# A change to a kernel

A Trainium2 kernel in raw Bass. Each change is traced through the code before it is run; then its result is given, and at the end why.

## The inputs

From the reference program:

~~~python
D_MODEL = 1024
BATCH = 1
SEQ = 256
DEPTH = 2
M_HEADS = 4
M_HEAD_DIM = 256
M_WIDTH = M_HEADS * M_HEAD_DIM
M_CHUNK = 128
CONV_WIDTH = 5
ATT_SLOTS = 8
ATT_HEAD_DIM = 64
ATT_PATTERNS = ((128, 1), (512, 4), (2048, 16))
N_PATTERNS = 3
ATT_HEADS = ATT_SLOTS * N_PATTERNS
ATT_WIDTH = ATT_HEADS * ATT_HEAD_DIM
ATT_OUT = ATT_SLOTS * ATT_HEAD_DIM
D_FF = -(-8 * D_MODEL // (3 * 256)) * 256
DN_ALPHA = (2 * DEPTH) ** 0.25
DN_BETA = (8 * DEPTH) ** -0.25
LN_EPS = 1e-5
NEG = -1e30
IN_SECTIONS = (2 * M_WIDTH, M_WIDTH, M_WIDTH, 4 * M_HEADS, 3 * ATT_WIDTH, 2 * D_MODEL)
N_IN = sum(IN_SECTIONS)
CTX_LEN = 256
GRID_W = 64
N_MIXERS = 4
MLP_HIDDEN = 4 * D_MODEL
N_MOD = 6
NORM_EPS = 1e-6
NEG_INF = -1e30
ATTN_HEADS = 16
ATTN_KV_HEADS = 4
ATTN_GROUP = ATTN_HEADS // ATTN_KV_HEADS
HEAD_DIM = D_MODEL // ATTN_HEADS
WINDOW = 128
ATTN_BLOCK = 128
ROPE_BASE = 10000.0
ROPE_AXIS_DIM = HEAD_DIM // 2
ROPE_FREQS = ROPE_AXIS_DIM // 2
GLA_HEADS = 4
GLA_VAL_DIM = D_MODEL
def setup_inputs(seed=0):
    out = dict(first_inputs(seed))
    for name, value in second_inputs(seed + 1).items():
        if name != "x":
            out[name + "_2"] = value
    return out
def setup_inputs(seed=0):
    import zlib
    import numpy as np
    out = dict(_drawn_inputs(seed))
    spreads = {}
    factors = {'conv_w': 5.326,
     'conv_b': 58.199,
     'gn_w': 8.0,
     'b_ada': 5.21,
     'g_pre_mix_2': 4.575,
     'g_post_mix_2': 6.206,
     'g_pre_mlp_2': 6.005,
     'g_post_mlp_2': 6.824,
     'attn_sink_2': 8.0,
     'gla_gate_bias_2': 3.632,
     'gla_g_norm_2': 40.021}
    for name, (base, spread) in spreads.items():
        noise = np.random.default_rng([zlib.crc32(name.encode()), seed]).standard_normal(out[name].shape)
        drawn = base * np.exp(spread * noise) if base else spread * noise
        out[name] = jnp.asarray(drawn.astype(out[name].dtype))
    for name, factor in factors.items():
        out[name] = (out[name] * factor).astype(out[name].dtype)
    return out
~~~

## The kernel

This version passes the check below. Parts that the changes do not touch are left out, as marked.

~~~python
import concourse.bass as bass
import concourse.mybir as mybir
import numpy as np
from contextlib import ExitStack
F32 = mybir.dt.float32
ALU = mybir.AluOpType
ACT = mybir.ActivationFunctionType
AX = mybir.AxisListType
P = 128
D = 1024
KD = D // P
T = 256
NT = T // P
DEPTH = 2
PW = 512
LN_EPS = 1e-5
RMS_EPS = 1e-6
# ... lines 18 to 59 left out
    for half in range(2):
# ... lines 61 to 63 left out
HEADS, KV, HD = 16, 4, 64
WINDOW, GRID_W, ROPE_BASE = 128, 64, 10000.0
G_HEADS, G_DK, G_DV, G_CHUNK, G_TAU = 4, 128, 256, 64, 16.0
# ... lines 67 to 77 left out
def second_constants():
# ... lines 79 to 81 left out
    first = (i % 32) < 16
# ... lines 83 to 91 left out
    attn = [rot, np.cos(ang), np.sin(ang), band]
    k, q = i[:, None], i[None, :]
    same = (k // G_CHUNK) == (q // G_CHUNK)
    gla = [same & (k <= q), (k // G_CHUNK) < (q // G_CHUNK), same & (k >= q), (k // G_CHUNK) > (q // G_CHUNK)]
# ... lines 96 to 102 left out
def first_constants():
    i = np.arange(P)
    ident = np.eye(P)
# ... lines 106 to 114 left out
    for tt in range(NT):
        rows = tc[tt * P:tt * P + P]
        for g, (win, dil) in enumerate(PATTERNS):
# ... lines 118 to 120 left out
            first = (0, T, T + P)[g]
# ... lines 122 to 126 left out
    at, out = 0, {}
# ... lines 128 to 133 left out
M, ARENA = memory([("RING", RING * KH * PW), ("ADAW", ADA_SLOTS * 2 * CK), ("JUNK", CK), ("CROW", 3 * CK),
# ... lines 135 to 148 left out
        self.engine, self.marks, self.count, self.phase_now = engine, marks, 0, ""
    def step(self, name=None):
        self.count += 1
        if name is not None:
            self.marks[Progress.phase, self.engine, name] = self.count
        return 1
    def drained(self, key):
        if key is None:
            return self.step()
        self.marks[Progress.phase, "drainer", key] = self.engine
        return self.step(key + " drained")
    def at(self, name):
        return self.marks.get((Progress.phase, self.engine, name), 1)
    def start(self, phase):
        self.over()
        Progress.phase, self.count, self.phase_now = phase, 0, phase
# ... lines 165 to 169 left out
def program(nc, a, out, marks):
    with ExitStack() as ctx:
# ... lines 172 to 176 left out
        rows1_in, rows2_in = sem("rows1_in"), sem("rows2_in")
# ... lines 178 to 187 left out
        PE, AC, DV = (Progress(n, marks) for n in ("pe", "act", "dve"))
        def area(start, *shape):
            n = int(np.prod(shape))
            v = arena[:, start:start + n]
            if len(shape) == 1:
                return v
            names = "abcd"[:len(shape)]
            return v.rearrange(f"p ({' '.join(names)}) -> p {' '.join(names)}", **dict(zip(names, shape)))
# ... lines 196 to 200 left out
        ident, ones, upper, lower = (cst[:, P * i:P * i + P] for i in range(4))
# ... lines 202 to 207 left out
        grow = area(M["GROW"], 2, D)
        H = area(M["H"], NT, D)
# ... lines 210 to 227 left out
        VA = area(M["VA"], NT, A_WIDTH)
        ctx_early = area(M["VA"], NT, D)
# ... lines 230 to 242 left out
        W = M["WORK"]
# ... lines 244 to 266 left out
        X = area(M2["X"], 4, D)
        sm = M2["SM2"]
        sink8 = area(sm, HEADS)
        ssq = area(sm + 16, 2, 4)
        aux1 = area(sm + 28, 4)
        roots = area(sm + 192, 2, 4)
        rst = area(sm + 200, 2, 4)
        xsq = area(sm + 208, 4)
        mean_sq, newton2 = area(sm + 212, 2), area(sm + 214, 2)
# ... lines 276 to 279 left out
        G0 = M2["GT2"]
# ... lines 281 to 288 left out
        csq = area(W, D)
# ... lines 290 to 327 left out
        def norm_places(tag):
            return aux({"attn": G0 + 12288, "gla": G0, "attn mlp": M2["UT2"], "gla mlp": M2["UT2"]}[tag])
        def tile(key):
            return banks[marks.get((Progress.phase, "bank", key), 0)]
        block = ctx.enter_context(nc.Block())
        @block.tensor
        def _(pe):
# ... lines 335 to 369 left out
            def release(w):
                st["free"] += -(-len(w) // KH)
            def drained(key, stage=None):
                stage = stage or Progress.phase
                who = marks.get((stage, "drainer", key))
                if who == "act":
                    pe.wait_ge(act_of[stage], AC.of(stage, key + " drained"))
                if who == "dve":
                    pe.wait_ge(dve_of[stage], DV.of(stage, key + " drained"))
# ... lines 379 to 678 left out
            def normed_transposes(tag, dg, tiles, over, stage=None):
                for tt in tiles:
                    pe.wait_ge(dve_of[stage or Progress.phase], DV.of(stage or Progress.phase, f"dg {tag} {tt}"))
                    for h in range(2):
                        key = f"{tag} {tt} {h}"
                        ps = open_tile(key, marks.get((stage or Progress.phase, "bank", f"{over} {h} {tt}")) if over else None)
                        for e in range(4):
                            ft = 4 * h + e
                            mm(ps[:, e * P:e * P + P], X[:, tt, ft * P:ft * P + P], dg[:, tt, :], done=key if e == 3 else None)
# ... lines 688 to 738 left out
                ps = open_tile("V" + key)
# ... lines 740 to 826 left out
            def mixed(p, tt, ks, w):
                key = f"mix {p} {tt}"
                if ks[0] == 0:
                    out_tiles[p, tt] = open_tile(key)
                    st["held"].add(marks[Progress.phase, "bank", key])
# ... lines 832 to 839 left out
            w_o = {}
            for t in range(8):
# ... lines 842 to 846 left out
                elif t == 6:
                    w_o[0] = panel()
                    mixed(0, 0, range(4), w_o[0])
                    mixed(0, 1, range(4), w_o[0])
                else:
                    for tt in range(2):
                        mixed(0, tt, range(4, 5), w_o[0])
                    mixed(0, 2, range(5), w_o[0])
# ... lines 855 to 859 left out
            for tt in range(3):
                mixed(0, tt, range(5, 6), w_o[0])
            mixed(0, 3, range(6), w_o[0])
            turned_probs(7)
            for tt in range(4):
                mixed(0, tt, range(6, 7), w_o[0])
            values(7)
            w_o[1] = panel()
            mixed(1, 0, range(7), w_o[1])
            for tt in range(4):
                mixed(0, tt, range(7, 8), w_o[0])
            release(w_o[0])
# ... lines 872 to 880 stand in the diff
                    gate_row("g2", adac[:, 5, :])
                    gate_row("g2x", adacx[:, 5, :])
            mlp("mlp", 4, attn_extra)
            PE.start("gla")
            pe_done, act_done, dve_done = pe_of["gla"], act_of["gla"], dve_of["gla"]
            normed_transposes("next", dg_next, range(2), "mlp out", "attn")
            evicted("next", range(2))
            def gz_(h):
# ... lines 889 to 895 left out
            for n in range(2):
                feature_tiles(f"GG {n}", w, n, UT2[:, :, :T])
                if n == 0:
                    normed_transposes("next", dg_next, range(2, 4), None, "attn")
# ... lines 900 to 906 left out
            release(w)
            for p in range(2):
# ... lines 909 to 913 left out
                release(w)
# ... lines 915 to 935 left out
            for h in range(G_HEADS):
# ... lines 937 to 975 left out
                if h + 1 < G_HEADS:
                    gq(h + 1)
                    if h + 2 == G_HEADS:
                        release(wq)
# ... lines 980 to 992 left out
            release(wg)
# ... lines 994 to 996 left out
            out_projection("mix", gOT, 2)
            normed_transposes("Y", norm_places("gla")[1], range(2), "mix")
            evicted("Y", range(2))
# ... lines 1000 to 1005 left out
        def _(act):
            def func(out, x, f, **kw):
                return nc.scalar.activation(out, x, f, **kw)
            def drain(key, out, f=ACT.Copy):
                return nc.scalar.activation(out, tile(key)[:, :out.free_size()], f)
            def modulated(tag, i):
                act.wait_ge(pe_done, PE.at(f"{tag} {i} full"))
                ps = tile(f"{tag} {i}")
                for j in range(2):
                    ft = 2 * i + j
                    func(UT[:, ft, :], ps[:, j * T:j * T + T], ACT.Identity, scale=colA[:, ft:ft + 1],
                        bias=colB[:, ft:ft + 1]).then_inc(
                        act_done, AC.drained(f"{tag} {i}" if j else None))
            def gate_row(key, x):
                for half in range(2):
                    act.wait_ge(pe_done, PE.at(f"{key} {half} full"))
                    drain(f"{key} {half}", grow[:, x, PW * half:PW * half + PW]).then_inc(
# ... lines 1023 to 1029 stand in the diff
            def context_modulated(j):
                act.wait_ge(pe_done, PE.at(f"C {j} full"))
                ps = tile(f"C {j}")
                for e in range(2):
                    ft = 2 * j + e
                    func(UT2[:, ft, T:], ps[:, e * T:e * T + T], ACT.Identity, scale=colX[:, 1, ft:ft + 1],
                        bias=adacx[:, 0, ft:ft + 1]).then_inc(act_done, AC.drained(f"C {j}" if e else None))
            def root_of(name, tt):
                act.wait_ge(dve_done, DV.at(f"{name} moments {tt}"))
                func(rstd[:, tt:tt + 1], mv[:, tt, 1:2], ACT.Sqrt, bias=LN_EPS).then_inc(act_done, AC.step(f"{name} root {tt}"))
            def tile_modulated(tag, tt, hs):
                for h in hs:
                    act.wait_ge(pe_done, PE.at(f"{tag} {tt} {h} full"))
                    ps = tile(f"{tag} {tt} {h}")
                    for e in range(4):
                        ft = 4 * h + e
                        func(UT[:, ft, tt * P:tt * P + P], ps[:, e * P:e * P + P], ACT.Identity, scale=colA[:, ft:ft + 1],
                            bias=colB[:, ft:ft + 1]).then_inc(act_done, AC.drained(f"{tag} {tt} {h}" if e == 3 else None))
            def root(name):
                act.wait_ge(dve_done, DV.at(name + " moments"))
                func(rstd[:, :], mv[:, :, 1], ACT.Sqrt, bias=LN_EPS).then_inc(act_done, AC.step(name + " root"))
            def act_mini(h, s):
                if s == 0:
                    act.wait_ge(dve_done, DV.at(f"negmax {h}"))
                    for j in range(4):
                        func(Am[:, j // 2, j % 2, :], Am[:, j // 2, j % 2, :], ACT.Exp, bias=small[:, 1, j:j + 1]).then_inc(
                            act_done, AC.step())
                    func(small[:, 3, :], small[:, 2, :], ACT.Exp, scale=-1.0).then_inc(act_done, AC.step(f"exp {h}"))
# ... lines 1058 to 1063 left out
                elif s == 2:
                    root(f"head {h}")
# ... lines 1066 to 1071 left out
            for l in range(DEPTH):
# ... lines 1073 to 1075 left out
                if l == 0:
                    act.wait_ge(c_in[0], 16)
                    func(csig[0], crow[:, 0, :D], ACT.Sigmoid).then_inc(act_done, AC.step("sigmoid 0"))
                    root("x")
# ... lines 1080 to 1135 left out
                def exponentials_of(u):
                    for n in (2 * u, 2 * u + 1):
                        act.wait_ge(dve_done, DV.at(f"slot negmax {n}"))
                        for tt in range(NT):
                            func(SC[n % 2][:, tt, :], SC[n % 2][:, tt, :], ACT.Exp, scale=A_DIM ** -0.5,
                                bias=att[:, n % 2, 1, tt:tt + 1], accum_out=att[:, n % 2, 2, tt:tt + 1]).then_inc(
# ... lines 1142 to 1184 left out
                for b in range(2):
                    for n in range(2, 4):
                        act.wait_ge(dve_done, DV.at(f"mix {n - 2}"))
# ... lines 1188 to 1196 left out
                act.dma_start(ctx_early, a["ctx"].rearrange("(t p) n -> p t n", p=P)).then_inc(params_in, 16)
# ... lines 1198 to 1206 left out
                if l == DEPTH - 1:
# ... lines 1208 to 1211 left out
                    act.wait_ge(dve_done, DV.at("colX X"))
                    for j in range(4):
                        context_modulated(j)
                for tt in range(NT):
                    root_of("ln2", tt)
            def flat(x):
                return x.rearrange("p a b -> p (a b)")
            def squares(tag, at, tt, half):
                act.wait_ge(pe_done, PE.at(f"{tag} {half} {tt} full"))
# ... lines 1221 to 1231 stand in the diff
            def norm_roots(tag, at, tiles_, after, evict=None):
# ... lines 1233 to 1239 stand in the diff
                    func(roots[:, 0, tt:tt + 1], ssq[:, 1, tt:tt + 1], ACT.Sqrt, scale=1.0 / D, bias=aux1[:, tt:tt + 1]).then_inc(
                        act_done, AC.step(f"{tag} root {tt}"))
                    if after:
                        act.wait_ge(dve_done, DV.at(f"{tag} x {tt}"))
                        x_root(after, at, tt)
                    if evict and tt:
                        evict(tt - 1)
                if evict:
                    evict(tiles_ - 1)
            def modulated2(tag, tt, sec):
                act.wait_ge(pe_done, PE.at(f"{tag} {tt} 0 full"))
                ps = tile(f"{tag} {tt} 0")
                for ft in range(4):
                    func(UT2[:, ft, tt * P:tt * P + P], ps[:, ft * P:ft * P + P], ACT.Identity,
                        scale=colX[:, tt // 2, ft:ft + 1], bias=(adacx if tt >= 2 else adac)[:, sec, ft:ft + 1]).then_inc(
                        act_done, AC.drained(f"{tag} {tt} 0" if ft == 3 else None))
            def mlp(tag, tiles_, extra):
                hid = GT2 if tiles_ == 4 else GT2n
                per = 4 // tiles_
                for j in range(MT // per):
                    act.wait_ge(pe_done, PE.at(f"{tag} in {j} full"))
                    ps = tile(f"{tag} in {j}")
                    x = hid[:, per * j:per * j + per, :].rearrange("p a b -> p (a b)")
                    func(x, ps[:, :], ACT.Relu).then_inc(act_done, AC.drained(f"{tag} in {j}"))
                    act.wait_ge(act_done, AC.count)
                    func(x, x, ACT.Square).then_inc(act_done, AC.step(f"{tag} hidden" if j == MT // per - 1 else None))
                    extra(j)
            AC.start("attn")
            pe_done, act_done, dve_done = pe_of["attn"], act_of["attn"], dve_of["attn"]
            last = f"layer {DEPTH - 1}"
# ... lines 1270 to 1276 stand in the diff
            for tt, h in ((0, 0), (0, 1), (1, 0)):
                act.wait_ge(pe_done, PE.at(f"X {tt} {h} full"))
                ps = tile(f"X {tt} {h}")
                for e in range(4):
                    ft = 4 * h + e
                    func(UT2[:, ft, tt * P:tt * P + P], ps[:, e * P:e * P + P], ACT.Identity, scale=colX[:, 0, ft:ft + 1],
                        bias=adac[:, 0, ft:ft + 1]).then_inc(act_done, AC.drained(f"X {tt} {h}" if e == 3 else None))
            def keys_values(key, t0):
# ... lines 1285 to 1287 left out
                act.wait_ge(pe_done, PE.at(f"V{key} full"))
                drain("V" + key, flat(VT[:, t0 // P:t0 // P + 2, :])).then_inc(act_done, AC.drained("V" + key))
            keys_values("C", T)
            for tt in range(2):
                func(X[:, 2 + tt, :], ctx_early[:, tt, :], ACT.Copy).then_inc(act_done, AC.step())
# ... lines 1293 to 1298 left out
            def latent_exps(t, e):
# ... lines 1300 to 1302 left out
                for tt in range(2):
                    func(lat[:, tt, :], lat[:, tt, :], ACT.Exp, scale=HD ** -0.5, bias=st_[:, 1, tt:tt + 1],
                        accum_out=st_[:, 2, tt:tt + 1]).then_inc(act_done, AC.step())
                n = 8 * (t // 4) + 4 * e + t % 4
                func(st_[:, 3, :], st_[:, 1, :], ACT.Exp, bias=sinks[:, n:n + 1]).then_inc(act_done, AC.step(f"hexp {t} {e}"))
            def context_exps(t, e):
# ... lines 1309 to 1313 left out
                for tt in range(2):
                    func(con[:, tt, :], ps[:, tt * T:tt * T + T], ACT.Exp, scale=HD ** -0.5,
                        bias=st_[:, 1, 2 + tt:3 + tt], accum_out=st_[:, 2, 2 + tt:3 + tt]).then_inc(
# ... lines 1317 to 1455 left out
        def _(dve):
            V = nc.vector
            st = {"ada": 0}
            def tt_(out, x, y, op):
                return V.tensor_tensor(out, x, y, op)
            def ts(out, x, s1, s2, op0, op1=None):
                return V.tensor_scalar(out, x, s1, s2, op0, op1) if op1 is not None else V.tensor_scalar(out, x, s1, None, op0)
            def stt(out, x, s, y, op0, op1, **kw):
                return V.scalar_tensor_tensor(out=out, in0=x, scalar=s, in1=y, op0=op0, op1=op1, **kw)
            def ada(q, n, conds, cols=(0, 1)):
# ... lines 1466 to 1468 left out
                if cols[-1] == 1:
                    dve.wait_ge(dve_done, DV.count)
                    dve.sem_inc(ada_free, 1)
            def products(w, q, conds, cols=(0, 1)):
                for c in cols:
                    for i, (tag, at) in enumerate(conds):
# ... lines 1475 to 1480 left out
                        stt(w[:, c, :] if last else junk, w[:, c, :], 1.0, crow[:, at, :], ALU.mult, ALU.mult,
                            accum_out=dst).then_inc(dve_done, DV.step(f"{tag} {q}"))
            def columns(tag, sec, at=None):
                c = slice(0, KD) if at is None else slice(2 * at, 2 * at + 2)
# ... lines 1485 to 1487 left out
                ts(colT[:, c], adac[:, sec + 1, c], 1.0, None, ALU.add).then_inc(dve_done, DV.step())
                dve.wait_ge(dve_done, DV.count)
                tt_(colA[:, c], colT[:, c], g, ALU.mult).then_inc(dve_done, DV.step())
                tt_(colB[:, c], colT[:, c], b, ALU.mult).then_inc(dve_done, DV.step())
                dve.wait_ge(dve_done, DV.count)
                tt_(colB[:, c], colB[:, c], adac[:, sec, c], ALU.add).then_inc(
                    dve_done, DV.step(f"cols {tag}" if at is None else f"cols {tag} {at}"))
            def modulated(tag, i):
                dve.wait_ge(pe_done, PE.at(f"{tag} {i} full"))
                ps = tile(f"{tag} {i}")
                for j in range(2):
                    ft = 2 * i + j
                    ts(UT[:, ft, :], ps[:, j * T:j * T + T], colA[:, ft:ft + 1], colB[:, ft:ft + 1], ALU.mult, ALU.add).then_inc(
                        dve_done, DV.drained(f"{tag} {i}" if j else None))
            def affine(tag):
                dve.wait_ge(pe_done, PE.at(f"{tag} 1 1 full"))
                for tt in range(NT):
                    tt_(H[:, tt, :], H[:, tt, :], rows[:, 0, :], ALU.mult).then_inc(dve_done, DV.step())
                dve.wait_ge(dve_done, DV.count)
                for tt in range(NT):
                    tt_(H[:, tt, :], H[:, tt, :], rows[:, 1, :], ALU.add).then_inc(
                        dve_done, DV.step(f"h {tag}" if tt else None))
            def moments(tt):
                for half in range(2):
                    o = 12 * tt + 6 * half
                    V.bn_stats(stats[:, o:o + 6], H[:, tt, PW * half:PW * half + PW]).then_inc(dve_done, DV.step())
            def reciprocal_root(r, root, v, t):
                V.reciprocal(r, root).then_inc(dve_done, DV.step())
                dve.wait_ge(dve_done, DV.count)
                tt_(t, r, r, ALU.mult).then_inc(dve_done, DV.step())
                dve.wait_ge(dve_done, DV.count)
# ... lines 1519 to 1524 stand in the diff
                V.bn_aggr(mv[:, tt, :], stats[:, 12 * tt:12 * tt + 12]).then_inc(dve_done, DV.step(f"{name} moments {tt}"))
                dve.wait_ge(dve_done, DV.count)
                ts(var[:, c], mv[:, tt, 1:2], LN_EPS, None, ALU.add).then_inc(dve_done, DV.step())
                dve.wait_ge(act_done, AC.at(f"{name} root {tt}"))
                dve.wait_ge(dve_done, DV.count)
                reciprocal_root(rstd[:, c], rstd[:, c], var[:, c], newton[:, c])
                dve.wait_ge(dve_done, DV.count)
                ts(H[:, tt, :], H[:, tt, :], mv[:, tt, 0:1], rstd[:, c], ALU.subtract, ALU.mult).then_inc(
                    dve_done, DV.step(f"{name} {tt}"))
            def tile_modulated(tag, tt, hs):
                for h in hs:
                    dve.wait_ge(pe_done, PE.at(f"{tag} {tt} {h} full"))
                    ps = tile(f"{tag} {tt} {h}")
                    for e in range(4):
                        ft = 4 * h + e
                        ts(UT[:, ft, tt * P:tt * P + P], ps[:, e * P:e * P + P], colA[:, ft:ft + 1], colB[:, ft:ft + 1],
                           ALU.mult, ALU.add).then_inc(dve_done, DV.drained(f"{tag} {tt} {h}" if e == 3 else None))
            def normalise(name):
                dve.wait_ge(dve_done, DV.count)
                for tt in range(NT):
                    V.bn_aggr(mv[:, tt, :], stats[:, 12 * tt:12 * tt + 12]).then_inc(
                        dve_done, DV.step(name + " moments" if tt else None))
                dve.wait_ge(dve_done, DV.count)
                ts(var, mv[:, :, 1], LN_EPS, None, ALU.add).then_inc(dve_done, DV.step())
                dve.wait_ge(act_done, AC.at(name + " root"))
                dve.wait_ge(dve_done, DV.count)
                reciprocal_root(rstd[:, :], rstd[:, :], var, newton)
                dve.wait_ge(dve_done, DV.count)
                for tt in range(NT):
                    ts(H[:, tt, :], H[:, tt, :], mv[:, tt, 0:1], rstd[:, tt:tt + 1], ALU.subtract, ALU.mult).then_inc(
                        dve_done, DV.step(name if tt else None))
            def residual(key, tt, half, g):
                n = 2 * half + tt
# ... lines 1558 to 1561 left out
                tt_(lnt[:, n % 2, :], ps[:, :], grow[:, g, PW * half:PW * half + PW], ALU.mult).then_inc(
                    dve_done, DV.drained(key))
                dve.wait_ge(dve_done, DV.count)
                x = H[:, tt, PW * half:PW * half + PW]
                stt(x, x, ALPHA, lnt[:, n % 2, :], ALU.mult, ALU.add).then_inc(dve_done, DV.step())
                dve.wait_ge(dve_done, DV.count)
                V.bn_stats(stats[:, 12 * tt + 6 * half:12 * tt + 6 * half + 6], x).then_inc(dve_done, DV.step())
            def make_diag(h):
                if h:
                    dve.wait_ge(pe_done, PE.at(f"A {h - 1} full"))
                for j in range(4):
                    ts(diag[:, j, :], ident, aB[:, 0, j // 2, j % 2, h:h + 1], None, ALU.mult).then_inc(
                        dve_done, DV.step(f"diag {h}" if j == 3 else None))
            def dve_mini(h, s):
                if s == 0:
# ... lines 1577 to 1593 left out
                    for j in range(4):
                        stt(Am[:, j // 2, j % 2, :], ps[:, (j % 2) * T:(j % 2) * T + T], M_DIM ** -0.5,
                            Am[:, j // 2, j % 2, :], ALU.mult, ALU.mult, accum_out=small[:, 4, j:j + 1]).then_inc(
                            dve_done, DV.drained(f"S {h}" if j == 3 else None))
                    dve.wait_ge(dve_done, DV.count)
                    stt(small[:, 5, :], small[:, 4, :], -1.0, small[:, 4, :], ALU.mult, ALU.max).then_inc(dve_done, DV.step())
                    dve.wait_ge(dve_done, DV.count)
                    tt_(small[:, 5, :], small[:, 5, :], small[:, 3, :], ALU.max).then_inc(dve_done, DV.step())
                    dve.wait_ge(dve_done, DV.count)
                    V.reciprocal(small[:, 6, :], small[:, 5, :]).then_inc(dve_done, DV.step())
# ... lines 1604 to 1606 left out
                    for tt in range(NT):
                        ts(Pm[:, tt, :], Am[:, 0, tt, :], small[:, 6, tt:tt + 1], None, ALU.mult).then_inc(dve_done, DV.step())
                    dve.wait_ge(dve_done, DV.count)
                    for tt in range(NT):
                        stt(Pm[:, tt, :], Am[:, 1, tt, :], small[:, 6, 2 + tt:3 + tt], Pm[:, tt, :], ALU.mult, ALU.add).then_inc(
                            dve_done, DV.step(f"P {h}" if tt else None))
                elif s == 2:
                    dve.wait_ge(pe_done, PE.at(f"HV {h} full"))
                    ps = tile(f"HV {h}")
                    for tt in range(NT):
                        V.bn_stats(stats[:, 6 * tt:6 * tt + 6], ps[:, tt * T:tt * T + T]).then_inc(dve_done, DV.step())
                    dve.wait_ge(dve_done, DV.count)
                    for tt in range(NT):
                        V.bn_aggr(mv[:, tt, :], stats[:, 6 * tt:6 * tt + 6]).then_inc(
                            dve_done, DV.step(f"head {h} moments" if tt else None))
                    dve.wait_ge(dve_done, DV.count)
                    ts(var, mv[:, :, 1], LN_EPS, None, ALU.add).then_inc(dve_done, DV.step())
                    dve.wait_ge(act_done, AC.at(f"head {h} root"))
                    dve.wait_ge(dve_done, DV.count)
                    reciprocal_root(rstd[:, :], rstd[:, :], var, newton)
                    dve.wait_ge(dve_done, DV.count)
                    for tt in range(NT):
                        ts(hn[:, tt, :], ps[:, tt * T:tt * T + T], mv[:, tt, 0:1], rstd[:, tt:tt + 1], ALU.subtract,
# ... lines 1630 to 1632 left out
                elif s == 3:
# ... lines 1634 to 1636 left out
                    for ft in range(2):
                        x = SIG[:, 2 * h + ft, :]
                        stt(x, ps[:, ft * T:ft * T + T], gn_w[:, 2 * h + ft:2 * h + ft + 1], x, ALU.mult, ALU.mult).then_inc(
                            dve_done, DV.drained(f"HT {h}" if ft else None))
                    if h == M_HEADS - 1:
                        marks[Progress.phase, "dve", "y_m"] = DV.count
            def gain_columns(tag, which, sec, both):
                for x in range(2 if both else 1):
                    ts(colX[:, x, :], (adacx if x else adac)[:, sec + 1, :], 1.0, None, ALU.add).then_inc(dve_done, DV.step())
                dve.wait_ge(dve_done, DV.count)
                for x in range(2 if both else 1):
                    tt_(colX[:, x, :], colX[:, x, :], gains[:, which, :], ALU.mult).then_inc(
# ... lines 1649 to 1662 stand in the diff
                V.bn_aggr(mv[:, tt, :], stats[:, 12 * tt:12 * tt + 12]).then_inc(dve_done, DV.step(f"{name} moments {tt}"))
                dve.wait_ge(dve_done, DV.count)
                ts(var[:, c], mv[:, tt, 1:2], LN_EPS, None, ALU.add).then_inc(dve_done, DV.step())
                if tt == 0:
                    dve.wait_ge(prev_in, 16 * DEPTH)
                stt(H[:, tt, :], H[:, tt, :], mv[:, tt, 0:1], rows[:, 0, :], ALU.subtract, ALU.mult).then_inc(
                    dve_done, DV.step())
                dve.wait_ge(act_done, AC.at(f"{name} root {tt}"))
                dve.wait_ge(dve_done, DV.count)
                reciprocal_root(rstd[:, c], rstd[:, c], var[:, c], newton[:, c])
                dve.wait_ge(dve_done, DV.count)
                stt(H[:, tt, :], H[:, tt, :], rstd[:, c], rows[:, 1, :], ALU.mult, ALU.add).then_inc(
# ... lines 1675 to 1677 left out
            dve.sem_inc(ada_free, ADA_SLOTS)
# ... lines 1679 to 1682 left out
            for l in range(DEPTH):
# ... lines 1684 to 1687 left out
                if l == 0:
                    dve.wait_ge(act_done, AC.at("sigmoid 0"))
                    tt_(crow[:, 0, :D], crow[:, 0, :D], csig[0], ALU.mult).then_inc(dve_done, DV.step())
# ... lines 1691 to 1694 left out
                    for i in range(4):
                        for q in (i, 4 + i):
                            dve.wait_ge(start_in[q], 16)
                            products(start_panel(q), q, [("ada", 0)])
                            if q == START_ORDER[0]:
                                dve.wait_ge(dve_done, DV.count)
                                dve.sem_inc(first_free, 1)
# ... lines 1702 to 1704 left out
                        if i:
                            dve.wait_ge(act_done, AC.at(f"T {i} drained"))
                            dve.wait_ge(dve_done, DV.count)
                            for ft in (2 * i, 2 * i + 1):
                                ts(UT[:, ft, :], UT[:, ft, :], colA[:, ft:ft + 1], colB[:, ft:ft + 1], ALU.mult,
                                   ALU.add).then_inc(dve_done, DV.step(f"mod {i}"))
# ... lines 1711 to 1792 left out
                for p in range(2):
# ... lines 1794 to 1800 left out
                    for n in range(2):
# ... lines 1802 to 1806 left out
                        tt_(sg[:, 2 * n + 1, :], ps[:, :], sg[:, 2 * n + 1, :], ALU.mult).then_inc(
                            dve_done, DV.drained(f"WB {j}"))
                        dve.wait_ge(dve_done, DV.count)
                        tt_(x, x, sg[:, 2 * n + 1, :], ALU.add).then_inc(dve_done, DV.step(f"mix {j}"))
                columns("U", 3)
                for half in range(2):
                    for tt in range(NT):
                        residual(f"WO {half} {tt}", tt, half, 0)
                        if half:
# ... lines 1816 to 1819 left out
                for j in range(FFT // 2):
# ... lines 1821 to 1823 left out
                    tt_(GT[:, 2 * j:2 * j + 2, :].rearrange("p a b -> p (a b)"), ps[:, :], sg[:, j % 4, :], ALU.mult).then_inc(
# ... lines 1825 to 1831 left out
                if l == DEPTH - 1:
                    dve.wait_ge(small_in, 16)
                    dve.wait_ge(dve_done, DV.count)
                    gain_columns("X", 0, 0, True)
                    diagonal("C", dgc, xsq[:, 2:4], roots[:, 1, 2:4], rst[:, 1, 2:4], 0, 2)
                    marks[Progress.phase, "dve", "dg C"] = DV.count
# ... lines 1838 to 1846 left out
                for half in range(2):
                    for tt in range(NT):
                        residual(f"W2 {half} {tt}", tt, half, 1)
                        if half:
                            (normalise_affine if l == DEPTH - 1 else normalise_tile)("ln2", tt)
            def modulated2(tag, tt, sec):
                dve.wait_ge(pe_done, PE.at(f"{tag} {tt} 1 full"))
                ps = tile(f"{tag} {tt} 1")
                for e in range(4):
                    ft = 4 + e
# ... lines 1857 to 1886 stand in the diff
                        evict(tt - 1)
                if evict:
                    evict(tiles_ - 1)
            DV.start("attn")
            pe_done, act_done, dve_done = pe_of["attn"], act_of["attn"], dve_of["attn"]
            ts(sink8, sinks, HD ** 0.5, None, ALU.mult).then_inc(dve_done, DV.step())
            for tt in range(NT):
                diagonal("X", dgc[:, 2 + tt:3 + tt, :], xsq[:, tt:tt + 1], roots[:, 1, tt:tt + 1], rst[:, 1, tt:tt + 1], tt)
            dve.wait_ge(pe_done, PE.at("X 1 1 full"))
            ps = tile("X 1 1")
            for e in range(4):
                ft = 4 + e
                ts(UT2[:, ft, P:2 * P], ps[:, e * P:e * P + P], colX[:, 0, ft:ft + 1], adac[:, 0, ft:ft + 1], ALU.mult,
                   ALU.add).then_inc(dve_done, DV.drained("X 1 1" if e == 3 else None))
            def rope(key, x, n):
# ... lines 1902 to 1904 left out
                tt_(turned[:, :n, :], y, sinT.unsqueeze(1).to_broadcast([P, n, T]), ALU.mult).then_inc(
                    dve_done, DV.drained(key))
                tt_(x, x, cosT.unsqueeze(1).to_broadcast([P, n, T]), ALU.mult).then_inc(dve_done, DV.step())
                dve.wait_ge(dve_done, DV.count)
                tt_(x, x, turned[:, :n, :], ALU.add).then_inc(dve_done, DV.step(key.replace("R", "rope ").replace("  ", " ")))
            def masked(t, e):
# ... lines 1911 to 1915 left out
                for tt in range(2):
                    dve.wait_ge(pe_done, PE.at(f"SL {t} {e} {tt} full"))
                    tt_(lat[:, tt, :], tile(f"SL {t} {e} {tt}")[:, :], band[:, tt, :], ALU.add).then_inc(
# ... lines 1919 to 1921 left out
                V.reduce_max(st_[:, 0, 2:4], tile(f"SX {t} {e}").rearrange("p (t s) -> p t s", t=2), AX.X).then_inc(
                    dve_done, DV.step())
                V.reduce_max(st_[:, 0, 0:2], lat, AX.X).then_inc(dve_done, DV.step())
                dve.wait_ge(dve_done, DV.count)
                ts(st_[:, 1, :], st_[:, 0, :], sink8[:, n:n + 1], -HD ** -0.5, ALU.max, ALU.mult).then_inc(
                    dve_done, DV.step(f"hmax {t} {e}"))
            def probabilities(t, e):
# ... lines 1929 to 1932 left out
                tt_(st_[:, 4, :], st_[:, 2, :], st_[:, 3, :], ALU.add).then_inc(dve_done, DV.step())
                dve.wait_ge(dve_done, DV.count)
                V.reciprocal(st_[:, 5, :], st_[:, 4, :]).then_inc(dve_done, DV.step())
                dve.wait_ge(dve_done, DV.count)
                for tt in range(2):
                    ts(lat[:, tt, :], lat[:, tt, :], st_[:, 5, tt:tt + 1], None, ALU.mult).then_inc(dve_done, DV.step())
                for tt in range(2):
                    ts(con[:, tt, :], con[:, tt, :], st_[:, 5, 2 + tt:3 + tt], None, ALU.mult).then_inc(
# ... lines 1941 to 1947 left out
                if t:
                    probabilities(t - 1, 1)
                if t < 7:
                    rope(f"R {t + 1}", QT[:, t + 1:t + 2, :T], 1)
                probabilities(t, 0)
            probabilities(7, 1)
            for q in range(16, 20):
                ada_turn(q, [("ada", 1), ("adax", 2)])
# ... lines 1956 to 1962 stand in the diff
            gate("g2x")
            for q in ADA_NEXT:
                ada_turn(q, [("next", 1), ("nextx", 2)])
            dve.wait_ge(dve_done, DV.count)
            dve.wait_ge(act_done, AC.at("Y 3 0 drained"))
            gain_columns("next", 2, 0, True)
            dve.wait_ge(act_done, AC.at("g2x 1 drained"))
            post("mlp out", "attn mlp", 4, (0, 1), rows2_in, 16 * (DEPTH + 1), "next", dg_next)
            DV.start("gla")
            pe_done, act_done, dve_done = pe_of["gla"], act_of["gla"], dve_of["gla"]
            for tt in range(4):
                modulated2("next", tt, 0)
            def chunked(x):
                return x.rearrange("p (c s) -> p c s", s=G_CHUNK)
            def magnitudes(h):
# ... lines 1978 to 1981 left out
                stt(lo, z, -1.0, z, ALU.mult, ALU.max).then_inc(dve_done, DV.step(f"gabs {h}"))
            def decays(h):
# ... lines 1984 to 1986 left out
                stt(z, z, 0.0, lo, ALU.min, ALU.subtract).then_inc(dve_done, DV.step())
# ... lines 1988 to 1990 left out
                for d in range(2):
                    V.tensor_tensor_scan(gL[:, h % 2, d, :], keep, gZ[:, d, :], 0.0, ALU.mult, ALU.add).then_inc(
                        dve_done, DV.step())
                dve.wait_ge(dve_done, DV.count)
                V.tensor_copy(gends[:, h % 2, :, :], gL[:, h % 2, :, G_CHUNK - 1:T:G_CHUNK]).then_inc(dve_done, DV.step())
                dve.wait_ge(dve_done, DV.count)
                tt_(gL[:, h % 2, 1, :], gL[:, h % 2, 1, :], gZ[:, 1, :], ALU.subtract).then_inc(dve_done, DV.step(f"gsum {h}"))
            def arguments(h):
# ... lines 1999 to 2001 left out
                tt_(chunked(gQD[:, 1, :]), ends[1], chunked(b[:, 1, :T]), ALU.subtract).then_inc(dve_done, DV.step())
                tt_(chunked(gKE[:, 0, :T]), chunked(b[:, 0, :T]), ends[0], ALU.subtract).then_inc(dve_done, DV.step())
                ts(gKE[:, 0, T:], b[:, 0, T:], b[:, 0, 2 * T - 1:2 * T], None, ALU.subtract).then_inc(
                    dve_done, DV.step(f"gargs {h}"))
            def products_of(h):
# ... lines 2007 to 2009 left out
                for e in range(2):
                    tt_(gQD[:, e, :], gQD[:, e, :], gQT[:, h, :], ALU.mult).then_inc(dve_done, DV.step())
                    tt_(gKI[:, e, :], gKI[:, e, :], gKT[:, h, :T], ALU.mult).then_inc(dve_done, DV.step())
                    tt_(gKE[:, e, :], gKE[:, e, :], gKT[:, h, :], ALU.mult).then_inc(dve_done, DV.step())
# ... lines 2014 to 2036 left out
            for h in range(G_HEADS):
                for tt in range(NT):
# ... lines 2039 to 2041 left out
                    tmp = gM
                    tt_(tmp, ps[:, :], gmask, ALU.mult).then_inc(dve_done, DV.drained(f"GA {h} {tt}"))
                    dve.wait_ge(dve_done, DV.count)
                    tt_(tmp[:, :T], tmp[:, :T], tmp[:, T:], ALU.add).then_inc(dve_done, DV.step())
                    dve.wait_ge(dve_done, DV.count)
                    tt_(gAT[:, tt, :], tmp[:, :P], tmp[:, P:T], ALU.add).then_inc(dve_done, DV.step(f"gat {h} {tt}"))
# ... lines 2048 to 2050 left out
                for d in range(2):
                    stt(gS[:, 1, d, :], gS[:, 0, d, :], gdec[:, d, 4:5], ps[:, d * T:d * T + T], ALU.mult, ALU.add).then_inc(
# ... lines 2053 to 2061 left out
                ts(mean_sq, gst[:, 0:2], 1.0 / G_DV, RMS_EPS, ALU.mult, ALU.add).then_inc(dve_done, DV.step())
                dve.wait_ge(dve_done, DV.count)
                reciprocal_root(gst[:, 4:6], gst[:, 2:4], mean_sq, newton2)
                dve.wait_ge(dve_done, DV.count)
                for tt in range(NT):
                    ts(gHN[:, tt, :], ps[:, tt * T:tt * T + T], gst[:, 4 + tt:5 + tt], None, ALU.mult).then_inc(
                        dve_done, DV.drained(f"GO {h}" if tt else None))
                marks[Progress.phase, "dve", f"ghn {h}"] = DV.count
                if h + 2 < G_HEADS:
                    magnitudes(h + 2)
                dve.wait_ge(act_done, AC.at(f"GG {h} drained"))
                dve.wait_ge(pe_done, PE.at(f"GH {h} full"))
                ps = tile(f"GH {h}")
                for ft in range(2):
                    x = gOT[:, 2 * h + ft, :]
                    stt(x, ps[:, ft * T:ft * T + T], g_norm[:, ft:ft + 1], x, ALU.mult, ALU.mult).then_inc(
                        dve_done, DV.drained(f"GH {h}" if ft else None))
# ... lines 2079 to 2085 stand in the diff
            dve.wait_ge(act_done, AC.at("g2 1 drained"))
            post("mlp out", "gla mlp", 2, (1,), rows2_in, 16 * (DEPTH + 2))
            DV.over()
        @block.sync
        def _(sp):
            sp.dma_start(crow[:, 0, :], a["conds"][0].partition_broadcast(P)).then_inc(c_in[0], 16)
            sp.dma_start(H[:, :, :], a["x"].rearrange("(t p) n -> p t n", p=P)).then_inc(x_in, 16)
            sp.dma_start(cst[:, :4 * P], a["consts"][:, :4 * P]).then_inc(cst_in, 16)
# ... lines 2094 to 2100 left out
            sp.wait_ge(dve_of["gla"], DV.of("gla", "end"))
            sp.dma_start(out.rearrange("(t p) n -> p t n", p=P), X[:, 0:2, :]).then_inc(out_done, 16)
# ... lines 2103 to 2114 left out
def host_layout(inputs):
# ... lines 2116 to 2153 left out
    w_o = f["attn_w_o_2"].reshape(1, 2, 2, 4, HD, D).transpose(0, 1, 3, 2, 4, 5).reshape(1, D, D)
# ... lines 2155 to 2178 left out
~~~

## The check

Each version is built for the chip and then run in the instruction-level simulator with its race detector on. The run must end, and the outputs must be finite and agree with the reference within bounds. A version can fail by a data race, a semaphore race, a deadlock, NaN or inf, wrong values, a read of memory that it has not written, or a refusal by the build. The simulator fills memory that was never written with NaN and refuses most reads of bytes that still belong to an earlier tile. The race detector takes semaphore waits and drains, with what follows from them, as order. Queue order serves between TensorE's matmuls and transposes, except in the row-tile case below; on another engine it does not order a compute instruction's write after an earlier compute instruction's read, whatever the distance. It also counts as data races, when nothing orders them, two engines on one PSUM bank and 32-partition quadrant, reads included; two matmuls from different row tiles of one tiling mode into one bank and quadrant; and two Pool instructions in which different Q7 cores both read or both write the same 16 partitions, the cores being counted from each operand's start partition. A wait on an engine's compute instruction covers its earlier compute instructions. Most reads of SBUF or PSUM bytes last written under another tensor's name are refused, padding included.

## Change 1, to the kernel above

~~~diff
--- before.py
+++ after.py
@@ -872,9 +872,11 @@
             mixed(1, 0, range(7, 8), w_o[1])
             for tt in range(1, 4):
                 mixed(1, tt, range(8), w_o[1])
-            release(w_o[1])
+                if tt == 3:
+                    release(w_o[1])
+                normed_transposes("Y", norm_places("attn")[1], range(tt - 1, tt), "mix")
+            normed_transposes("Y", norm_places("attn")[1], range(3, 4), "mix")
             st["held"].clear()
-            normed_transposes("Y", norm_places("attn")[1], range(4), "mix")
             evicted("Y", range(4))
             def attn_extra(j):
                 if j == 16:
@@ -1023,7 +1025,8 @@
                         act_done, AC.drained(f"{key} {half}"))
             def context_root(tt):
                 act.wait_ge(act_done, AC.count)
-                func(csq, ctx_early[:, tt, :], ACT.Square, accum_out=xsq[:, 2 + tt:3 + tt]).then_inc(act_done, AC.step())
+                func(csq, ctx_early[:, tt, :], ACT.Square, accum_out=xsq[:, 2 + tt:3 + tt]).then_inc(
+                    act_done, AC.step(f"C x squares {tt}"))
                 act.wait_ge(act_done, AC.count)
                 func(roots[:, 1, 2 + tt:3 + tt], xsq[:, 2 + tt:3 + tt], ACT.Sqrt, scale=1.0 / D, bias=RMS_EPS).then_inc(
                     act_done, AC.step(f"C x root {tt}"))
@@ -1221,11 +1224,11 @@
                 ps = tile(f"{tag} {half} {tt}")
                 act.wait_ge(act_done, AC.count)
                 func(norm_places(at)[3][:, :PW], ps[:, :PW], ACT.Square, accum_out=ssq[:, half, tt:tt + 1]).then_inc(
-                    act_done, AC.step())
+                    act_done, AC.step(f"{tag} squares {half} {tt}"))
             def x_root(tag, at, tt):
                 act.wait_ge(act_done, AC.count)
                 func(norm_places(at)[3], X[:, tt, :], ACT.Square, accum_out=xsq[:, tt:tt + 1]).then_inc(
-                    act_done, AC.step())
+                    act_done, AC.step(f"{tag} x squares {tt}"))
                 act.wait_ge(act_done, AC.count)
                 func(roots[:, 1, tt:tt + 1], xsq[:, tt:tt + 1], ACT.Sqrt, scale=1.0 / D, bias=RMS_EPS).then_inc(
                     act_done, AC.step(f"{tag} x root {tt}"))
@@ -1233,7 +1236,8 @@
                 for tt in range(tiles_):
                     squares(tag, at, tt, 0)
                 act.wait_ge(act_done, AC.count)
-                func(aux1[:, :tiles_], ssq[:, 0, :tiles_], ACT.Identity, scale=1.0 / D, bias=RMS_EPS).then_inc(act_done, AC.step())
+                func(aux1[:, :tiles_], ssq[:, 0, :tiles_], ACT.Identity, scale=1.0 / D, bias=RMS_EPS).then_inc(
+                    act_done, AC.step(f"{tag} first half"))
                 for tt in range(tiles_):
                     squares(tag, at, tt, 1)
                     act.wait_ge(act_done, AC.count)
@@ -1270,7 +1274,7 @@
             for tt in range(NT):
                 act.wait_ge(dve_of[last], DV.of(last, f"x {tt}"))
                 act.wait_ge(act_done, AC.count)
-                func(csq, H[:, tt, :], ACT.Square, accum_out=xsq[:, tt:tt + 1]).then_inc(act_done, AC.step())
+                func(csq, H[:, tt, :], ACT.Square, accum_out=xsq[:, tt:tt + 1]).then_inc(act_done, AC.step(f"X x squares {tt}"))
                 act.wait_ge(act_done, AC.count)
                 func(roots[:, 1, tt:tt + 1], xsq[:, tt:tt + 1], ACT.Sqrt, scale=1.0 / D, bias=RMS_EPS).then_inc(
                     act_done, AC.step(f"X x root {tt}"))
@@ -1519,6 +1523,13 @@
                 stt(t, t, -0.5, v, ALU.mult, ALU.mult).then_inc(dve_done, DV.step())
                 dve.wait_ge(dve_done, DV.count)
                 stt(r, t, 1.5, r, ALU.add, ALU.mult).then_inc(dve_done, DV.step())
+            def inverse_root(r, root, v, t):
+                V.reciprocal(r, root).then_inc(dve_done, DV.step())
+                dve.wait_ge(dve_done, DV.count)
+                stt(t, v, r, r, ALU.mult, ALU.mult).then_inc(dve_done, DV.step())
+                dve.wait_ge(dve_done, DV.count)
+                stt(r, t, 3.0, r, ALU.subtract, ALU.mult).then_inc(dve_done, DV.step())
+                dve.wait_ge(dve_done, DV.count)
             def normalise_tile(name, tt):
                 c = slice(tt, tt + 1)
                 dve.wait_ge(dve_done, DV.count)
@@ -1649,14 +1660,15 @@
                         dve_done, DV.step(f"colX {tag}" if x == both else None))
                 dve.wait_ge(dve_done, DV.count)
             def diagonal(tag, dg, sq, root, r, tt, n=1):
-                for i in range(tt, tt + n):
-                    dve.wait_ge(act_done, AC.at(f"{tag} x root {i}"))
-                ts(mean_sq[:, :n], sq, 1.0 / D, RMS_EPS, ALU.mult, ALU.add).then_inc(dve_done, DV.step())
-                dve.wait_ge(dve_done, DV.count)
-                reciprocal_root(r, root, mean_sq[:, :n], newton2[:, :n])
-                dve.wait_ge(dve_done, DV.count)
                 for i in range(n):
-                    ts(dg[:, i, :], ident, r[:, i:i + 1], None, ALU.mult).then_inc(dve_done, DV.step(f"dg {tag} {tt + i}"))
+                    c = slice(i, i + 1)
+                    dve.wait_ge(act_done, AC.at(f"{tag} x squares {tt + i}"))
+                    dve.wait_ge(dve_done, DV.count)
+                    ts(mean_sq[:, 1:2], sq[:, c], 1.0 / D, RMS_EPS, ALU.mult, ALU.add).then_inc(dve_done, DV.step())
+                    dve.wait_ge(act_done, AC.at(f"{tag} x root {tt + i}"))
+                    dve.wait_ge(dve_done, DV.count)
+                    inverse_root(r[:, c], root[:, c], mean_sq[:, 1:2], newton2[:, 1:2])
+                    ts(dg[:, i, :], ident, r[:, c], -0.5, ALU.mult, ALU.mult).then_inc(dve_done, DV.step(f"dg {tag} {tt + i}"))
             def normalise_affine(name, tt):
                 c = slice(tt, tt + 1)
                 dve.wait_ge(dve_done, DV.count)
@@ -1857,30 +1869,47 @@
                     ts(UT2[:, ft, tt * P:tt * P + P], ps[:, e * P:e * P + P], colX[:, tt // 2, ft:ft + 1],
                        (adacx if tt >= 2 else adac)[:, sec, ft:ft + 1], ALU.mult, ALU.add).then_inc(
                         dve_done, DV.drained(f"{tag} {tt} 1" if e == 3 else None))
-            def post(tag, at, tiles_, rows_used, rows_sem, n, after=None, dg=None, evict=None):
+            def post(tag, at, tiles_, rows_used, rows_sem, n, after=None, dg=None, evict=None, z=None):
                 gp, _, tmp, _ = norm_places(at)
                 dve.wait_ge(rows_sem, n)
                 dve.wait_ge(dve_done, DV.count)
                 for x in rows_used:
-                    tt_(grow[:, x, :], grow[:, x, :], gp, ALU.mult).then_inc(dve_done, DV.step())
+                    stt(grow[:, x, :], grow[:, x, :], -0.5, gp, ALU.mult, ALU.mult).then_inc(dve_done, DV.step())
+                dve.wait_ge(dve_done, DV.count)
+                def gained(half, tt):
+                    dve.wait_ge(pe_done, PE.at(f"{tag} {half} {tt} full"))
+                    c = slice(PW * half, PW * half + PW)
+                    tt_(z[:, tt, c], tile(f"{tag} {half} {tt}")[:, :], grow[:, rows_used[tt // 2], c], ALU.mult).then_inc(
+                        dve_done, DV.step())
+                if z is not None:
+                    for tt in range(tiles_):
+                        gained(0, tt)
+                        dve.wait_ge(act_done, AC.at(f"{tag} squares 0 {tt}"))
+                        DV.drained(f"{tag} 0 {tt}")
+                        dve.sem_inc(dve_done, 1)
                 for tt in range(tiles_):
+                    r = rst[:, 0, tt:tt + 1]
+                    if z is not None:
+                        gained(1, tt)
+                    dve.wait_ge(act_done, AC.at(f"{tag} first half"))
+                    dve.wait_ge(act_done, AC.at(f"{tag} squares 1 {tt}"))
+                    dve.wait_ge(dve_done, DV.count)
+                    stt(mean_sq[:, 0:1], ssq[:, 1, tt:tt + 1], 1.0 / D, aux1[:, tt:tt + 1], ALU.mult, ALU.add).then_inc(
+                        dve_done, DV.drained(f"{tag} 1 {tt}" if z is not None else None))
                     dve.wait_ge(act_done, AC.at(f"{tag} root {tt}"))
                     dve.wait_ge(dve_done, DV.count)
-                    stt(mean_sq[:, 0:1], ssq[:, 1, tt:tt + 1], 1.0 / D, aux1[:, tt:tt + 1], ALU.mult, ALU.add).then_inc(
-                        dve_done, DV.step())
-                    dve.wait_ge(dve_done, DV.count)
-                    reciprocal_root(rst[:, 0, tt:tt + 1], roots[:, 0, tt:tt + 1], mean_sq[:, 0:1], newton2[:, 0:1])
-                    for half in range(2):
-                        key = f"{tag} {half} {tt}"
-                        dve.wait_ge(pe_done, PE.at(key + " full"))
-                        ps = tile(key)
+                    inverse_root(r, roots[:, 0, tt:tt + 1], mean_sq[:, 0:1], newton2[:, 0:1])
+                    x = X[:, tt, :]
+                    if z is not None:
+                        stt(x, z[:, tt, :], r, x, ALU.mult, ALU.add).then_inc(dve_done, DV.step(f"{tag} x {tt}"))
+                    else:
+                        for half in range(2):
+                            key = f"{tag} {half} {tt}"
+                            dve.wait_ge(pe_done, PE.at(key + " full"))
+                            stt(tmp[:, half, :], tile(key)[:, :], r, grow[:, rows_used[tt // 2], PW * half:PW * half + PW],
+                                ALU.mult, ALU.mult).then_inc(dve_done, DV.drained(key))
                         dve.wait_ge(dve_done, DV.count)
-                        stt(tmp[:, half, :], ps[:, :], rst[:, 0, tt:tt + 1],
-                            grow[:, rows_used[tt // 2], PW * half:PW * half + PW], ALU.mult, ALU.mult).then_inc(
-                            dve_done, DV.drained(key))
-                    dve.wait_ge(dve_done, DV.count)
-                    x = X[:, tt, :]
-                    tt_(x, x, tmp.rearrange("p a b -> p (a b)"), ALU.add).then_inc(dve_done, DV.step(f"{tag} x {tt}"))
+                        tt_(x, x, tmp.rearrange("p a b -> p (a b)"), ALU.add).then_inc(dve_done, DV.step(f"{tag} x {tt}"))
                     if after:
                         diagonal(after, dg[:, tt:tt + 1, :], xsq[:, tt:tt + 1], roots[:, 1, tt:tt + 1], rst[:, 1, tt:tt + 1], tt)
                     if evict and tt:
@@ -1956,7 +1985,8 @@
             dve.wait_ge(act_done, AC.at("g1x 1 drained"))
             dve.wait_ge(dve_done, DV.count)
             gain_columns("Y", 1, 3, True)
-            post("mix", "attn", 4, (0, 1), rows1_in, 16, "Y", norm_places("attn")[1], lambda tt: modulated2("Y", tt, 3))
+            post("mix", "attn", 4, (0, 1), rows1_in, 16, "Y", norm_places("attn")[1], lambda tt: modulated2("Y", tt, 3),
+                 area(G0 + 6144, 4, D))
             for q in ADA_TAIL:
                 ada_turn(q, [("ada", 1), ("adax", 2)])
             gate("g2")
@@ -2079,7 +2109,8 @@
             dve.wait_ge(act_done, AC.at("g1 1 drained"))
             dve.wait_ge(dve_done, DV.count)
             gain_columns("Y", 3, 3, False)
-            post("mix", "gla", 2, (0,), rows1_in, 32, "Y", norm_places("gla")[1], lambda tt: modulated2("Y", tt, 3))
+            post("mix", "gla", 2, (0,), rows1_in, 32, "Y", norm_places("gla")[1], lambda tt: modulated2("Y", tt, 3),
+                 area(G0 + 3584, 2, D))
             for q in ADA_TAIL:
                 ada_turn(q, [("ada", 1)])
             gate("g2")
~~~

### Trace

1. Hunks in order.
- PE, attn: `release(w_o[1])` moves inside the loop. The Y transposes are split to one tile behind `mixed(1, tt, ...)`. Touches the mix and Y banks.
- ACT `context_root`, `squares`, `x_root`, `norm_roots` and the X squares only gain names on existing steps.
- DVE: new `inverse_root`. `diagonal` becomes per-tile, using `mean_sq[:, 1:2]` and `newton2[:, 1:2]`.
- `post`: gains are scaled by -0.5, there is a new buffer `z`, new `gained` reads of PSUM, and a bare `sem_inc(dve_done, 1)`.
- Both mix calls pass a `z`: `area(G0 + 6144, 4, D)` and `area(G0 + 3584, 2, D)`.

2. Can the PE order deadlock? The loop issues mix 1 1, Y 0, mix 1 2, Y 1, mix 1 3, Y 2, and then Y 3. Y 0 waits for `dg Y 0`. DVE reaches it after `gained(0, 0..3)`, `gained(1, 0)`, ACT squares 0 0..3, squares 1 0, root 0 and the x square of tile 0. These need mix 0 0..3 and mix 1 0, all issued before Y 0. Y 1 needs mix 1 1, and Y 2 needs mix 1 2, both already issued. ACT's `x_root` for tile 0 waits for `mix x 0`, which DVE writes before `diagonal`. No cycle shows.

3. Banks: four mix 0 tiles plus four mix 1 tiles make eight. Y tt goes over the banks of mix 0 tt and mix 1 tt, which are still in `st["held"]` until the loop ends, so mix 1 2 should not be given a Y bank. The body of `open_tile` is left out, but `held.clear()` still follows every mix. `release(w_o[1])` comes at tt == 3 after the last mixed call, so the panel's last reader is already issued.

4. Arithmetic of `inverse_root`: t = v·r·r, then r becomes (t − 3)·r. This is −2 times r(1.5 − 0.5·v·r²). `diagonal` multiplies ident by r and by −0.5, giving the proper value. In `post`, grow carries −0.5 and multiplies r once in both branches. The old step had the same Newton form through t = −0.5·v·r². The values agree. The operands are [P, 1] scalars and SBUF tensors on VectorE, which are legal.

5. Names: `diagonal("C", ..., n=2)` waits for "C x squares 0" and "C x squares 1", written by `context_root`. "X x squares" is named in attn, and "Y x squares" and "next x squares" come through `x_root(after, at, tt)`. "mix first half" is named as well. Reads of sq happen after the square's own completion. In `diagonal`, `mean_sq` column 1 is separate from the column 0 used by `post`, and each reuse follows a wait on `DV.count`.

6. Is the bare increment a semaphore race? Let c be the count before `gained(0, 0)`. Its tensor op brings c+1, and then `dve.sem_inc(dve_done, 1)` makes c+2. The PSUM page of the Trainium skill says a sequencer semaphore op waits only for dispatch of earlier instructions. So the bare increments of tiles 0 and 1 might reach c+2 while `gained(0, 0)` still runs. Who waits for c+2? PE does, for "mix 0 0 drained", when it opens Y 0 0. But `normed_transposes` first does `pe.wait_ge(... DV.of(..., f"dg {tag} {tt}"))`, a higher value. DVE passes its own `dve.wait_ge(dve_done, DV.count)` after `gained(1, 0)`, at c+9, which needs all nine increments. That makes the later PE wait harmless on the printed lines.

7. `gained(0, tt)` reads PSUM: `dve.wait_ge(pe_done, PE.at(f"{tag} {half} {tt} full"))`, then `tt_(z[:, tt, c], tile(f"{tag} {half} {tt}")[:, :], ...)`. Who else reads that bank? ACT `squares(tag, at, tt, 0)` waits for the same "full" and for its own `AC.count`, and then runs Square on `ps[:, :PW]`, where ps is `tile(f"{tag} {half} {tt}")`. Both are the bank of mix 0 tt, on all 128 partitions.

8. Is there an order between the two for tile 0? The only wait that joins them is `dve.wait_ge(act_done, AC.at(f"{tag} squares 0 {tt}"))`, and it stands after `gained(0, tt)`. It therefore orders the drained mark after the square, but not the DVE read. From the other side, `squares` has no `dve_done` wait at all. DVE's earlier waits in this phase, such as "g1x 1 drained", do not name the mix squares.

9. A middle trip: at tt = 1, DVE has waited for squares 0 0, and then reads mix 0 1 once it is full. ACT may be in squares 0 1 at the same time. At tt = 3 it is the same with squares 0 3. In the second half, `gained(1, tt)` comes before `dve.wait_ge(act_done, AC.at(f"{tag} squares 1 {tt}"))`. ACT's squares 1 1 follows `mix x 0`, which precedes DVE's `gained(1, 1)` too, so both can start after that one event. Nothing separates them.

10. Did the old code have this pair? There each DVE read of the bank stood after `dve.wait_ge(act_done, AC.at(f"{tag} root {tt}"))`, which covers squares 1 tt and, before it, squares 0 tt. The change removes that wait from in front of the reads. The PSUM page states that ScalarE reading beside VectorE reading in one bank and quadrant collides, and the check counts reads as well. The same happens in gla with `post("mix", "gla", 2, ...)`.

11. Remaining places: attn z covers G0+6144 to G0+10240, below the norm places at G0+12288. In gla z covers G0+3584 to G0+5632, and what the gla norm places occupy from G0 is left out. What else lives in these ranges is left out, so nothing is concluded. The mlp calls pass no z and keep the read after the root wait.

12. Weighing: the ACT and DVE reads of one mix bank are unordered on every tile, and both start from the same PE mark, so overlap is likely in time and unordered in any case. The bare `sem_inc` is a weaker suspicion, shielded by the `dg Y` wait. The forecast is a data race in the form of a PSUM bank conflict, first at mix 0 0 in attn.

Verdict before the run: it fails with a data race (chance of passing: 7 in 100).

### Result

The version failed with a data race.

~~~text
PsumBankConflict: PSUM bank conflict (core 0): DVE READ(bank3) and the earlier Activation READ(bank3) both use PSUM bank 3, partitions 0-31, and nothing orders them: the earlier instruction is Activation instruction #514 and engine DVE is only synchronized with Activation instructions through #512.
Prior Instruction I-7278 : ACT Activation wait:S[act_done attn]>=170 out=[dt.float32@arena_set+51154:[[53010, 128], [1, 512]], dt.float32@arena_set+31842:[[53010, 128], [1, 1]]] in=[dt.float32@bank3_set:[[512, 128], [1, 512]], 0, 1, 0] func=ActivationFunctionType.Square  update:S[act_done attn]++1
Current Instruction I-10179 : DVE TensorTensor wait:S[pe_done attn]>=134 out=[dt.float32@arena_set+42450:[[53010, 128], [1, 512]]] in=[dt.float32@bank3_set:[[512, 128], [1, 512]], dt.float32@arena_set+25682:[[53010, 128], [1, 512]]] op=AluOpType.mult  update:S[dve_done attn]++1
~~~

## Trying a fix

Steps 7 to 10 found it: I-10179, DVE's `gained` read of bank3, is unordered with ACT's Square #514; DVE knows only #512. `gained` needs each square's wait before its read. Then its own increment can mark the bank drained, replacing step 6's bare `sem_inc`.

~~~diff
--- before.py
+++ after.py
@@ -1879,13 +1879,11 @@
                 def gained(half, tt):
                     dve.wait_ge(pe_done, PE.at(f"{tag} {half} {tt} full"))
+                    dve.wait_ge(act_done, AC.at(f"{tag} squares {half} {tt}"))
                     c = slice(PW * half, PW * half + PW)
                     tt_(z[:, tt, c], tile(f"{tag} {half} {tt}")[:, :], grow[:, rows_used[tt // 2], c], ALU.mult).then_inc(
-                        dve_done, DV.step())
+                        dve_done, DV.drained(f"{tag} {half} {tt}"))
                 if z is not None:
                     for tt in range(tiles_):
                         gained(0, tt)
-                        dve.wait_ge(act_done, AC.at(f"{tag} squares 0 {tt}"))
-                        DV.drained(f"{tag} 0 {tt}")
-                        dve.sem_inc(dve_done, 1)
                 for tt in range(tiles_):
                     r = rst[:, 0, tt:tt + 1]
@@ -1896,5 +1894,5 @@
                     dve.wait_ge(dve_done, DV.count)
                     stt(mean_sq[:, 0:1], ssq[:, 1, tt:tt + 1], 1.0 / D, aux1[:, tt:tt + 1], ALU.mult, ALU.add).then_inc(
-                        dve_done, DV.drained(f"{tag} 1 {tt}" if z is not None else None))
+                        dve_done, DV.step())
                     dve.wait_ge(act_done, AC.at(f"{tag} root {tt}"))
                     dve.wait_ge(dve_done, DV.count)
~~~

Each DVE read of a mix bank now follows ACT's square of that bank, in both halves and both phases, so PE's wait for the read covers both readers. No cycle arises: `squares 1 tt` needs only PE and the earlier `mix x`, which DVE has already issued. Every `dve_done` increment in `post` now comes from a Vector instruction. The remaining risk is the two `z` ranges, whose other users are left out and could race or hold live data. Chance of passing: 75 in 100.

The patched version passed the check.

The passing run confirms that the order before both reads is enough and that no other check fails, the two `z` ranges included; the patched version was not run on a chip. The patch cures the fault. It gives up the overlap of DVE's multiply with ACT's square on one bank, and keeps the early release. Replacing the bare `sem_inc` was not tested alone. The printed mlp calls pass no `z` and need no mending.

## Why change 1 failed

Two engines on one bank and quadrant need an order, reads included: the check says so, and so does the Trainium skill's PSUM page. That page measured ScalarE and VectorE reads colliding on trn2, with error 1004 and mostly wrong data. Before the change, `AC.at(f"{tag} root {tt}")` stood before DVE's reads and covered both squares. On a chip the fault could show when the two reads overlap in time; that was not run.

The trace in hindsight. Steps 7 and 8 decided it. Recounted: c+9 in step 6 is eight increments plus `gained(1, 0)`; z ends at G0+10240 and G0+5632. The result settles the missing order for one pair; the second-half and gla pairs of steps 9 and 10 were not reported. Step 3 rested on the left-out `open_tile`, and step 11 left the z overlap open; the patched version keeps both z areas and passed. The bare `sem_inc` doubted in step 6 is absent from the patched version, where the multiply carries the drained mark; whether it was a fault was not run.

To carry over. When a change moves a VectorE read of a PSUM tile ahead of a wait on ScalarE, check whether ScalarE reads or writes the same bank and quadrant with nothing to order the two; two reads need an order there too, and a wait placed after the read gives none.
